# A change to a kernel

A Trainium2 kernel in Tile. Each change is traced through the code before it is run; then its result is given, and at the end why.

## The inputs

From the reference program:

~~~python
D_MODEL = 1024
BATCH = 1
SEQ = 512
DEPTH = 2
DEC_BATCH = 1
DEC_SEQ = 512
PAST_LEN = 128
N_MIXERS = 2
N_RET_LAYERS = (DEPTH + 1) // 2
N_ATT_LAYERS = DEPTH // 2
GRID_W = 64
ROPE_THETA = 10000.0
EPS = 1e-6
RET_HEADS = 4
RET_DK = D_MODEL // RET_HEADS
RET_DV = 2 * D_MODEL // RET_HEADS
RET_CHUNK = 128
RET_IN = 2 * RET_HEADS * RET_DK + 2 * RET_HEADS * RET_DV
ATT_HD = 128
ATT_Q_HEADS = D_MODEL // ATT_HD
ATT_KV_HEADS = 2
ATT_GROUP = ATT_Q_HEADS // ATT_KV_HEADS
ATT_IN = (ATT_Q_HEADS + 2 * ATT_KV_HEADS) * ATT_HD
ATT_BLOCK = 128
D_FF = 4 * D_MODEL
kernel_name = 'hybrid_retention_gqa_adaln_encoder'
_drawn_inputs = setup_inputs
def setup_inputs(seed: int = 0) -> dict:
    key = jax.random.key(seed)
    ks = jax.random.split(key, 18)
    f32 = jnp.float32
    def nrm(k, shape, fan_in):
        return jax.random.normal(k, shape, f32) * (fan_in ** -0.5)
    gam_f = 1.0 - 2.0 ** (-5.0 - np.arange(RET_HEADS))
    gam = np.stack([gam_f, gam_f[::-1]])
    base = jnp.asarray(np.log(gam / (1.0 - gam)), f32)
    ret_decay = base[None] + 0.1 * jax.random.normal(ks[9], (N_RET_LAYERS, 2, RET_HEADS), f32)
    return {
        'x_prompt': jax.random.normal(ks[0], (BATCH, SEQ, D_MODEL), f32),
        'x_sample': jax.random.normal(ks[1], (DEC_BATCH, DEC_SEQ, D_MODEL), f32),
        'c_prompt': jax.random.normal(ks[2], (BATCH, D_MODEL), f32),
        'c_sample': jax.random.normal(ks[3], (DEC_BATCH, D_MODEL), f32),
        'mod_w': nrm(ks[4], (DEPTH, D_MODEL, 6 * D_MODEL), D_MODEL),
        'mod_b': 0.02 * jax.random.normal(ks[5], (DEPTH, 6 * D_MODEL), f32),
        'norm1_g': 1.0 + 0.05 * jax.random.normal(ks[6], (DEPTH, D_MODEL), f32),
        'norm2_g': 1.0 + 0.05 * jax.random.normal(ks[7], (DEPTH, D_MODEL), f32),
        'ret_w_in': nrm(ks[8], (N_RET_LAYERS, D_MODEL, RET_IN), D_MODEL),
        'ret_decay': ret_decay,
        'ret_w_out': nrm(ks[10], (N_RET_LAYERS, RET_HEADS * RET_DV, D_MODEL), RET_HEADS * RET_DV),
        'att_w_in': nrm(ks[11], (N_ATT_LAYERS, D_MODEL, ATT_IN), D_MODEL),
        'att_q_gain': 1.0 + 0.05 * jax.random.normal(ks[12], (N_ATT_LAYERS, ATT_HD), f32),
        'att_k_gain': 1.0 + 0.05 * jax.random.normal(ks[13], (N_ATT_LAYERS, ATT_HD), f32),
        'att_w_out': nrm(ks[14], (N_ATT_LAYERS, ATT_Q_HEADS * ATT_HD, D_MODEL), ATT_Q_HEADS * ATT_HD),
        'mlp_w1': nrm(ks[15], (DEPTH, D_MODEL, D_FF), D_MODEL),
        'mlp_w2': nrm(ks[16], (DEPTH, D_FF, D_MODEL), D_FF),
        'final_g': 1.0 + 0.05 * jax.random.normal(ks[17], (D_MODEL,), f32),
    }
def setup_inputs(seed=0):
    import zlib
    import numpy as np
    out = dict(_drawn_inputs(seed))
    spreads = {}
    factors = {'att_q_gain': 8.0, 'att_k_gain': 8.0}
    for name, (base, spread) in spreads.items():
        noise = np.random.default_rng([zlib.crc32(name.encode()), seed]).standard_normal(out[name].shape)
        drawn = base * np.exp(spread * noise) if base else spread * noise
        out[name] = __import__('jax').numpy.asarray(drawn.astype(out[name].dtype))
    for name, factor in factors.items():
        out[name] = (out[name] * factor).astype(out[name].dtype)
    return out
~~~

## The kernel

This version passes the check below. Parts that the changes do not touch are left out, as marked.

~~~python
from contextlib import ExitStack, contextmanager
import concourse.bass as bass
import concourse.tile as tile
from concourse import mybir
from concourse._compat import with_exitstack
F32 = mybir.dt.float32
F32R = mybir.dt.float32r
BF16 = mybir.dt.bfloat16
I32 = mybir.dt.int32
AF = mybir.ActivationFunctionType
ALU = mybir.AluOpType
AX = mybir.AxisListType
P = 128
T = 512
KD = 8
EPS = 1e-6
ORDER_FIRST = "q0 q1 z0 q2 z1 z2 q3 z3"
ORDER = "g1 g2 g3 q0 z0 q1 z1 q2 z2 z3 q3"
PACE = 0.55
PACE_LAST = 1.0
SQ_W = 8
SQ_RAW = 3
SQ_SUM = 4
SQ_F = 15
HEADS_FIRST = 30
@with_exitstack
def kernel_body(
    ctx: ExitStack,
    tc: tile.TileContext,
    xs,
    cs,
    modw,
    modb,
    n1g,
    n2g,
    fg,
    wq0,
    wri,
    rdec,
    wro,
    wai,
    qgain,
    kgain,
    wao,
    w1,
    w2,
    ident_d,
# ... lines 48 to 51 left out
):
    nc = tc.nc
    act = nc.scalar.activation
    tt = nc.vector.tensor_tensor
# ... lines 56 to 58 left out
    strict = [True]
    def ld(dst, src):
        ins = nc.sync.dma_start(dst, src)
        if strict[0]:
            tc.keep_in_program_order(ins)
        ld.last = ins
    const = ctx.enter_context(tc.tile_pool(name="const", bufs=1))
    rp = ctx.enter_context(tc.tile_pool(name="rp", bufs=48))
    fp = ctx.enter_context(tc.tile_pool(name="fp", bufs=12))
    pp = ctx.enter_context(tc.tile_pool(name="pp", bufs=8))
    sm = ctx.enter_context(tc.tile_pool(name="sm", bufs=6))
    line = sm.tile([P, 48], F32, name="line", bufs=1)
    nc.vector.memset(line, 0.0)
    mixer = ExitStack()
    def mixer_pools(**kw):
        return [mixer.enter_context(tc.tile_pool(name=n, bufs=b, **kw)) for n, b in (("xfp", 3), ("wp", 4), ("rawp", 2))]
    xfp, wp, rawp = mixer_pools()
    dp = mixer.enter_context(tc.tile_pool(name="dp", bufs=1))
    psa = ctx.enter_context(tc.tile_pool(name="psa", bufs=4, space=bass.MemoryType.PSUM))
    dram = ctx.enter_context(tc.tile_pool(name="dram", bufs=1, space=bass.MemoryType.DRAM))
    def rtile():
        return rp.tile([P, T], F32R, tag="r", name="r")
    def sftile():
        return rp.tile([P, T], F32, tag="r", name="rs")
    def ftile():
        return fp.tile([P, T], F32, tag="f", name="f")
    def r2tile():
        return r2p.tile([P, T], F32R, tag="r2", name="r2")
    def f2tile():
        return f2p.tile([P, T], F32, tag="f2", name="f2")
    ps = {}
    @contextmanager
    def banks_of(**tags):
        with ExitStack() as st:
            for t, n in tags.items():
                ps[t] = st.enter_context(tc.tile_pool(name="ps" + t, bufs=n, space=bass.MemoryType.PSUM))
            yield
            for t in tags:
                del ps[t]
    def bank(t):
        return ps[t].tile([P, T], F32, tag=t, name="p" + t)
    def mbank():
        return bank("m") if "m" in ps else abank()
    def ptile():
        return pp.tile([P, T], F32, tag="p", name="p")
    def xtile():
        return xfp.tile([P, T], F32, tag="x", name="xf")
    def abank():
        return psa.tile([P, T], F32, tag="a", name="pa")
    def small(w):
        return sm.tile([P, w], F32, tag=f"s{w}", name=f"s{w}")
    dec = const.tile([P, 8], F32)
    lg = const.tile([P, 8], F32)
    nc.scalar.dma_start(dec, rdec.to_broadcast([P, 8]))
    ident = const.tile([P, P], F32)
    ones = const.tile([P, P], F32)
    nc.vector.memset(ones, 1.0)
    mhalf = const.tile([P, 16], F32)
    nc.vector.memset(mhalf, -0.5)
    mb_sb = const.tile([P, 96], F32)
    gn_sb = const.tile([P, 5, KD], F32)
    bg, loaded = [], []
    pace = [0.0, 0.0]
    def bg_dot():
        if loaded:
            f, hv = loaded.pop()
            f(hv)
    def bg_load():
        if bg:
            f, g = bg.pop(0)
            loaded.append((g, f()))
    def tick(ins):
        pace[1] += pace[0]
        if pace[1] >= 1.0:
            with tc.issue_after(ins.ins):
                bg_dot()
            bg_load()
            pace[1] -= 1.0
    def flush():
        while bg or loaded:
            bg_dot()
            bg_load()
    sq = {}
    def rawtile():
        return sq["p"].tile([P, 1024], F32, tag="raw", name="rawq", bufs=SQ_RAW)
    def wtile():
        return sq["p"].tile([P, T], F32R, tag="w", name="wh", bufs=SQ_W)
    def sumtile():
        return sq["s"].tile([P, T], F32, tag="sum", name="sum")
    def sqtile():
        return sq["f"].tile([P, T], F32R, tag="sf", name="sf")
    def wk(w, k):
        if isinstance(w, list):
            w, k = w[k // 4], k % 4
        return tuple(z[:, k * P:(k + 1) * P] for z in w)
    def piece(src, alloc=None):
        if sq:
            raw = rawtile()
            ld(raw, src)
            return [split(raw[:, t * T:(t + 1) * T], alloc or wtile) for t in range(2)]
        hi, lo, ins = load_piece(src)
        tick(ins)
        return hi, lo
    def load_piece(src):
        raw = rawp.tile([P, 1024], F32, tag="raw", name="raw")
        ld(raw, src)
        hi = wp.tile([P, 1024], F32R, tag="whi", name="whi")
        lo = wp.tile([P, 1024], F32R, tag="wlo", name="wlo")
        act(hi, raw, AF.Copy)
        ins = tt(lo, raw, hi.bitcast(F32), ALU.subtract)
        return hi, lo, ins
    def piece2(src, pages):
        if not pages:
            hi, lo = piece(src)
            return [(hi[:, t * T:(t + 1) * T], lo[:, t * T:(t + 1) * T]) for t in range(2)]
        raw = rawp.tile([P, 1024], F32, tag="raw", name="raw")
        ld(raw, src)
        return [split(raw[:, t * T:(t + 1) * T]) for t in range(2)]
    def mm3(ps, a, b, first, last):
        mm(ps, a[0], b[0], start=first, stop=False)
        mm(ps, a[0], b[1], start=False, stop=False)
        return mm(ps, a[1], b[0], start=False, stop=last)
    def split(src_f32, alloc=None):
        alloc = alloc or rtile
        hi, lo = alloc(), alloc()
        split.last = act(hi, src_f32, AF.Copy)
        split.dve = tt(lo, src_f32, hi.bitcast(F32), ALU.subtract)
        return hi, lo
    def rsqrt_small(v, w, pool=False):
        y = small(w)
        if pool:
            rsqrt_small.last = nc.gpsimd.tensor_tensor(y, v, mhalf[:, 0:w], ALU.pow)
            return y
        a, b = small(w), small(w)
        ts(y.bitcast(I32), v.bitcast(I32), -0.5, 1597463007.0, ALU.mult, ALU.add)
        tt(a, y, y, ALU.mult)
        stt(a, a, -0.1875, v, ALU.mult, ALU.mult)
# ... lines 196 to 200 left out
        return y
    def fetch(src, alloc=xtile, eng=nc.gpsimd):
        t = alloc()
        eng.dma_start(t, src)
        return t
    class Stats:
        def __init__(self):
            self.acc, self.n = None, 0
        def add(self, x):
            if self.acc is None:
                self.acc = ftile()
                act(self.acc, x, AF.Square)
            else:
                sq = ftile()
                act(sq, x, AF.Square)
                tt(self.acc, self.acc, sq, ALU.add)
        def diag(self, st=None, pool=False):
# ... lines 218 to 229 left out
        def spread(self, dg, sb=False):
            bc = mbank()
            mm(bc, ones, dg, start=True, stop=True)
            if not sb:
                return bc
            bs = ftile()
            act(bs, bc, AF.Copy)
            return bs
    def modulate(x, s, b, bc):
        u = ftile()
        stt(u, x, s, bc, ALU.mult, ALU.mult)
        hi, lo = rtile(), rtile()
        act(hi, u, AF.Identity, bias=b)
        modulate.last = stt(lo, u, b, hi.bitcast(F32), ALU.add, ALU.subtract)
        return hi, lo
    def modulate_pool(x, s, b, bc):
        u, full, hi, lo = ftile(), ftile(), rtile(), rtile()
        nc.gpsimd.tensor_tensor(u, x, bc, ALU.mult)
        act(hi, u, AF.Identity, bias=b, scale=s)
        act(full, u, AF.Identity, bias=b, scale=s)
        tt(lo, full, hi.bitcast(F32), ALU.subtract)
        return hi, lo
    def stats_of(tiles):
        st = Stats()
        for x in tiles:
            st.add(x)
        return st
    def modulate_keep(x, s, b, bc, dst):
        u, full, hi, lo = ftile(), ftile(), rtile(), rtile()
        stt(u, x, s, bc, ALU.mult, ALU.mult)
        act(hi, u, AF.Identity, bias=b)
        act(full, u, AF.Identity, bias=b)
        tt(lo, full, hi.bitcast(F32), ALU.subtract)
        nc.gpsimd.dma_start(dst, full)
        return hi, lo
    class Norm:
        def __init__(self, st, tiles, s, b, sb=False, pool=(), keep=None):
            self.pool, self.keep = pool, keep
            self.st, self.tiles, self.s, self.b, self.sb, self.h = st, tiles, s, b, sb, []
        def a(self):
            self.dg = self.st.diag()
        def c(self):
            self.bc = self.st.spread(self.dg, self.sb)
        def m(self, n=KD):
            for k in range(len(self.h), min(KD, len(self.h) + n)):
                a = (self.tiles(k), self.s[:, k:k + 1], self.b[:, k:k + 1], self.bc)
                if self.keep is not None:
                    self.h.append(modulate_keep(*a, self.keep[k]))
                    continue
                f = modulate_pool if k in self.pool else modulate
                self.h.append(f(*a))
        def steps(self, per=2):
            self.a()
            yield
            self.c()
            yield
            while len(self.h) < KD:
                self.m(per)
                yield
# ... lines 289 to 291 left out
    def cond(s):
        halves = []
        for hf in range(2):
            c = f2tile()
            th = f2tile()
            ld(c, cs[s:s + 1, hf * T:(hf + 1) * T].to_broadcast([P, T]))
            act(th, c, AF.Tanh, scale=0.5)
            stt(c, th, 1.0, c, ALU.add, ALU.mult)
            halves.append(c)
        return halves
    def cond_row(s):
        halves = []
        for hf in range(2):
            c, th = sftile(), sftile()
            ld(c[0:1, :], cs[s:s + 1, hf * T:(hf + 1) * T])
            act(th[0:1, :], c[0:1, :], AF.Tanh, scale=0.5)
            stt(c[0:1, :], th[0:1, :], 1.0, c[0:1, :], ALU.add, ALU.mult)
            ps = abank()
            mm(ps, ones[0:1, :], c[0:1, :], start=True, stop=True)
            w = f2tile()
            act(w, ps, AF.Copy)
            halves.append(w)
        return halves
    modc = {}
    gain_of = {(0, 1): 0, (1, 1): 1, (0, 4): 2, (1, 4): 3}
    def dot(a, w, cb, k):
        for hf in range(2):
            junk = sm.tile([P, T], BF16, tag="junk", name="junk", bufs=1)
            stt(junk, w[hf], 0.5, cb[hf], ALU.mult, ALU.mult, accum_out=a[:, 2 * k + hf:2 * k + hf + 1])
    def mod_cols(a, layer, ch, s, k0, k1):
        col = modc[layer, ch, s]
        av = a.rearrange("p (k t) -> p k t", t=2)
        c0 = layer * 48 + ch * KD
        c = col[:, k0:k1]
        tt(c, av[:, k0:k1, 0], mb_sb[:, c0 + k0:c0 + k1], ALU.add)
        tt(c, c, av[:, k0:k1, 1], ALU.add)
        gi = gain_of.get((layer, ch))
        if gi is not None:
            stt(c, c, 1.0, gn_sb[:, gi, k0:k1], ALU.add, ALU.mult)
    def new_col(layer, ch, s):
        modc[layer, ch, s] = const.tile([P, KD], F32, name=f"mc{layer}_{ch}_{s}")
    def mod_chunk(cb, layer, ch, seqs=(0, 1), alt=False):
        accs = {s: small(2 * KD) for s in seqs}
        for s in seqs:
            new_col(layer, ch, s)
        def load(k):
            get = xtile if alt and k % 2 else f2tile
            hv = [get(), get()]
            for hf in range(2):
                nc.gpsimd.dma_start(hv[hf], modw[layer, ch * KD + k][:, hf * T:(hf + 1) * T])
            return hv
        def step(k, hv):
            for s in seqs:
                dot(accs[s], hv, cb[s], k)
            if k == KD - 1:
                for s in seqs:
                    mod_cols(accs[s], layer, ch, s, 0, KD)
        for k in range(KD):
            bg.append((lambda k=k: load(k), lambda hv, k=k: step(k, hv)))
    def decay_logs():
        gs, gt = nc.gpsimd.tensor_scalar, nc.gpsimd.tensor_tensor
        a, u, w = small(8), small(8), small(8)
        gs(a, dec, -1.0, 0.0, ALU.mult, ALU.add)
        tt(a, a, dec, ALU.max)
        act(u, a, AF.Exp, scale=-1.0)
        gs(w, u, 2.0, 0.0, ALU.add, ALU.add)
        nc.vector.reciprocal(w, w)
        gt(u, u, w, ALU.mult)
        gt(w, u, u, ALU.mult)
        nc.vector.memset(a, 1.0 / 23)
        for n in range(10, -1, -1):
            gt(a, a, w, ALU.mult)
            gs(a, a, 1.0, 1.0 / (2 * n + 1), ALU.mult, ALU.add)
        gt(a, a, u, ALU.mult)
        r = small(8)
        ts(r, dec, -1.0, 0.0, ALU.mult, ALU.max)
        gs(a, a, -2.0, 0.0, ALU.mult, ALU.add)
        gt(lg, a, r, ALU.subtract)
    strip_pool = [None]
    def decay_strip(h, alloc=None):
        get = ld if alloc else nc.gpsimd.dma_start
        alloc = alloc or ftile
        d = dp.tile([P, 896], F32, tag="d", name="dstrip")
        for hf in range(2):
            sl = slice(hf * 448, (hf + 1) * 448)
            a, b = alloc(), alloc()
            get(a[:, 0:448], posneg[0][:, sl])
            get(b[:, 0:448], posneg[1][:, sl])
            nc.gpsimd.tensor_scalar(a[:, 0:448], a[:, 0:448], lg[:, h:h + 1], 0.0, ALU.mult, ALU.add)
            nc.gpsimd.tensor_scalar(b[:, 0:448], b[:, 0:448], lg[:, 4 + h:5 + h], 0.0, ALU.mult, ALU.add)
            strip_pool[0] = nc.gpsimd.tensor_tensor(d[:, sl], a[:, 0:448], b[:, 0:448], ALU.add)
            act(d[:, sl], d[:, sl], AF.Exp)
        return d
    class Ret:
        def __init__(self, s, x, h):
            self.s, self.x, self.h = s, x, h
        def rope(self, a, b):
            t1, t2 = ftile(), ftile()
            tt(t1, a, rope_c, ALU.mult)
            tt(t2, b, rope_s, ALU.mult)
            tt(t1, t1, t2, ALU.subtract)
            ra = split(t1)
            t3, t4 = ftile(), ftile()
            tt(t3, a, rope_s, ALU.mult)
            tt(t4, b, rope_c, ALU.mult)
            tt(t3, t3, t4, ALU.add)
            return [ra, split(t3)]
# ... lines 399 to 412 left out
        def v_piece(self, n, i, banks):
            w = piece(wri[n, 4 + i])
            for t in range(2):
                k = 2 * i + t
                wv = (w[0][:, t * T:(t + 1) * T], w[1][:, t * T:(t + 1) * T])
                self.v_kt(banks, k, wv)
        def v_kt(self, banks, k, wv):
            for j in range(4):
                hj = tuple(z[:, j * P:(j + 1) * P] for z in self.h[k])
                mm3(banks[j], hj, wv, k == 0, k == KD - 1)
        def v(self, n):
            banks = [abank() for _ in range(4)]
            for i in range(4):
                self.v_piece(n, i, banks)
            self.vv = [split(b) for b in banks]
        def scores(self, n, d):
            self.st = []
            for l in range(4):
                ps = mbank()
                for e in range(2):
                    kl = tuple(z[:, l * P:(l + 1) * P] for z in self.k[e])
                    mm3(ps, kl, self.q[e], e == 0, e == 1)
                w = ftile()
                o = 384 - 128 * l
                stt(w, ps, 0.0625, d[:, o:o + T], ALU.mult, ALU.mult)
                self.st.append(split(w))
        def g_mm(self, n, e, alloc):
            w = piece(wri[n, 8 + e])
            ps = alloc()
            for k in range(KD):
                sl = slice(k * P, (k + 1) * P)
                mm3(ps, (w[0][:, sl], w[1][:, sl]), self.h[k], k == 0, k == KD - 1)
            return ps
        def g_ev(self, e, ps):
            if e == 0:
                self.g2 = []
            g2 = ftile()
            act(g2, ps, AF.Tanh, scale=0.5)
            stt(g2, g2, 1.0, ps, ALU.add, ALU.mult)
            self.g2.append(g2)
        def g(self, n, es):
            for e in es:
                self.g_ev(e, self.g_mm(n, e, mbank))
        def y(self, n):
# ... lines 457 to 474 left out
            for j in range(4):
                t = ftile()
                act(t, banks[j], AF.Identity, bias=nb[:, j:j + 1], scale=r[:, j:j + 1])
                self.t.append(t)
        def tz(self, es):
            if es[0] == 0:
                self.z = []
            for e in es:
                ps = mbank()
                for j in range(4):
                    nc.tensor.transpose(ps[:, j * P:(j + 1) * P], self.t[j][:, e * P:(e + 1) * P], ident)
                w = ftile()
                stt(w, ps, 0.5, self.g2[e], ALU.mult, ALU.mult)
                self.z.append(split(w))
                self.last = split.last
        def out(self, n, after=None):
            g1 = modc[0, 2, self.s]
            for i in range(4):
                w = piece(wro[n, i])
                for t in range(2):
                    o = 2 * i + t
                    ps = mbank()
                    for k in range(4):
                        sl = slice((t * 4 + k) * P, (t * 4 + k + 1) * P)
                        mm3(ps, (w[0][:, sl], w[1][:, sl]), self.z[k], k == 0, k == 3)
                    stt(self.x[o], ps, g1[:, o:o + 1], self.x[o], ALU.mult, ALU.add)
                    if after is not None:
                        after(o)
    class Mlp:
        def __init__(self, L):
            self.L, self.x, self.h, self.hh = L, [None, None], [None, None], [[], []]
        def w1(self, g, f):
            return piece(w1[self.L, g * 4 + f])
        def w2(self, g, i, alloc=None):
            return piece(w2[self.L, g, i], alloc)
        def up(self, w, s):
            ps = mbank()
            for k in range(KD):
                mm3(ps, wk(w, k), self.h[s][k], k == 0, k == KD - 1)
            r = ftile()
            act(r, ps, AF.Relu)
            stt(r, ps, 0.0, r, ALU.max, ALU.mult)
            self.hh[s].append(split(r))
        def down(self, w, i, s, after=None):
            x, g2 = self.x[s], modc[self.L, 5, s]
            for t in range(2):
                o = 2 * i + t
                ps = mbank()
                for k in range(4):
                    mm3(ps, wk(w, t * 4 + k), self.hh[s][k], k == 0, k == 3)
                stt(x[o], ps, g2[:, o:o + 1], x[o], ALU.mult, ALU.add)
                if after is not None:
                    after(o)
        def downs_stream(self, g, s, buf, st):
            g2 = modc[self.L, 5, s]
            for i in range(4):
                w = self.w2(g, i)
                for t in range(2):
                    o = 2 * i + t
                    xo = fetch(buf[o])
                    ps = mbank()
                    for k in range(4):
                        sl = slice((t * 4 + k) * P, (t * 4 + k + 1) * P)
                        mm3(ps, (w[0][:, sl], w[1][:, sl]), self.hh[s][k], k == 0, k == 3)
                    stt(xo, ps, g2[:, o:o + 1], xo, ALU.mult, ALU.add)
                    st.add(xo)
                    nc.gpsimd.dma_start(buf[o], xo)
                yield
        def group(self, g):
            self.hh = [[], []]
            for f in range(4):
                w = self.w1(g, f)
                for s in range(2):
                    self.up(w, s)
            for i in range(4):
                w = self.w2(g, i)
                for s in range(2):
                    self.down(w, i, s)
        def ups(self, g, s, fs):
            if fs[0] == 0:
                self.hh[s] = []
            for f in fs:
                self.up(self.w1(g, f), s)
        def downs(self, g, s, after=None):
            for i in range(4):
                self.down(self.w2(g, i), i, s, after)
                yield
    def product(ps, w, form, first):
        n = len(form)
        for k in range(n):
            a, b = wk(w, k), form[k]
            more = dict(skip_group_check=not first)
            mm(ps, a[0], b[0], start=first and k == 0, stop=False, **more)
            mm(ps, a[0], b[1], start=False, stop=False, **more)
            mm(ps, a[1], b[0], start=False, stop=k == n - 1, **more)
    def seven(load1, load2, form, done):
# ... lines 571 to 574 left out
        A = abank()
# ... lines 576 to 580 left out
        B = mbank()
# ... lines 582 to 594 left out
        Y = mbank()
# ... lines 596 to 609 left out
    def in_turn(units, after):
        units = list(units)
        def go(n, *js):
            for j in js:
                if 0 <= n < len(units):
                    run(units[n], 1)
                    after(n, j)
        for n in range(len(units) + 1):
            go(n, 1, 2)
            go(n - 1, 4)
# ... lines 620 to 622 left out
    def combine(b11, b12, b21, b22, get, over=False):
        t1, t2 = get(), get()
        t3, t4 = (b12, b21) if over else (get(), get())
        tt(t1, b11, b12, ALU.subtract)
        stt(t2, t1, -1.0, b22, ALU.mult, ALU.subtract)
        tt(t3, b22, b12, ALU.subtract)
        stt(t4, t2, -1.0, b21, ALU.mult, ALU.subtract)
        return {5: t1, 6: t2, 7: t3, 4: t4}
    class Wide:
        def __init__(self, m, hpark, hhpark, place):
            self.m, self.hpark, self.hhpark, self.place, self.b = m, hpark, hhpark, place, []
        def h_fetch(self, k):
            self.b.append([fetch(self.hpark[s][kt], ftile) for kt in (k, k + 4) for s in range(2)])
        def h_forms(self, k):
            m = self.m
            if k == 0:
                self.f = {i: [] for i in (1, 2, 3, 4, 5, 6, 7)}
            for i, t in combine(*self.b.pop(0), ftile, True).items():
                self.f[i].append(split(t, self.place(i, k)))
            self.f[1].append(m.h[0][k])
            self.f[2].append(m.h[0][k + 4])
            self.f[3].append(m.h[1][k + 4])
        def up(self, f0, f1, n, whole):
            m, out = self.m, self.hhpark[n]
            u = {}
            def put(i, t):
                nc.gpsimd.dma_start(out[i - 1], t)
            def done(i, ps):
                if i == 1:
                    u[1] = ftile()
                    act(u[1], ps, AF.Copy)
                elif i == 2:
                    tt(u[1], ps, u[1], ALU.add)
                    b = ptile()
                    act(u[1], u[1], AF.Relu)
                    act(b, u[1], AF.Square)
                    u[11] = b
                    put(1, b)
                elif i == 6:
                    u[2] = ftile()
                    act(u[2], ps, AF.Copy)
                elif i == 5:
                    u[5] = ps
                elif i == 7:
                    c = ftile()
                    act(c, ps, AF.Copy)
                    tt(c, u[5], c, ALU.add)
                    b = ptile()
                    stt(b, c, 0.0, c, ALU.min, ALU.mult)
                    u[22] = b
                    put(3, b)
                elif i == 4:
                    r, b = ftile(), ptile()
                    act(r, ps, AF.Relu, scale=-1.0)
                    act(b, r, AF.Square)
                    u[21] = b
                    put(2, b)
                else:
                    tt(u[2], ps, u[2], ALU.add)
                    b = ptile()
                    stt(b, u[2], 0.0, u[2], ALU.max, ALU.mult)
                    if not whole:
                        put(4, b)
                        return
                    for i, t in combine(u[11], b, u[21], u[22], ftile).items():
                        put(i, t)
            L = m.L
            return seven(lambda t: ld(t, w1[L, f0]), lambda t: ld(t, w1[L, f1]),
                         lambda i: self.f[i], done)
        def fetch_form(self, src, j):
            tiles = []
            for k in range(4):
                hi, lo = self.place(j, k)(), self.place(j, k)()
                nc.gpsimd.dma_start(lo.bitcast(F32), src(k))
                tiles.append((hi, lo))
            def cut():
                for hi, lo in tiles:
                    raw = lo.bitcast(F32)
                    act(hi, raw, AF.Copy)
                    tt(lo, raw, hi.bitcast(F32), ALU.subtract)
            return tiles, cut
        def down(self, c, g, i):
            m = self.m
            L = m.L
            def form(j):
                return self.forms[c][j]
            def add(ps, s, t, neg):
                o = 2 * i + t
                x, gate = m.x[s][o], (self.neg if neg else lambda s: modc[L, 5, s])(s)
                stt(x, ps, gate[:, o:o + 1], x, ALU.mult, ALU.add)
            def done(j, ps):
                if j in (1, 2):
                    add(ps, 0, 0, False)
                elif j in (6, 3):
                    add(ps, 1, 0, False)
                elif j in (7, 5):
                    add(ps, 1, 1, True)
                else:
                    add(ps, 0, 1, True)
            def load(t):
                return lambda r: ld(r.rearrange("p (g c) -> p g c", g=2),
                                    w2[L, g:g + 2, i][:, :, t * T:(t + 1) * T].rearrange("g p c -> p g c"))
            return seven(load(0), load(1), form, done)
        def neg(self, s):
            return self.ng[s]
        def negate(self):
            self.ng = []
            for s in range(2):
                t = const.tile([P, KD], F32, name=f"ng{self.m.L}_{s}")
                ts(t, modc[self.m.L, 5, s], -1.0, None, ALU.mult)
                self.ng.append(t)
    def wide_mlp(wide, m):
        pairs = [(8 * c + k + 4, 8 * c + k + 8) for c in range(3) for k in range(4)] + [(28, 29), (30, 31)]
        units = [wide.up(f0, f1, n, n < 12) for n, (f0, f1) in enumerate(pairs)]
        first = len(units)
        units += [wide.down(c, 1 + 2 * c, i) for c in range(3) for i in range(4)]
        wide.forms = [{}, {}, {}]
        late = []
        m.x, m.hh = [[], []], [[], []]
        def fetch_x(i):
            for s, alloc in ((0, ftile), (1, ptile)):
                m.x[s] += [fetch(park[s][2 * i + t], alloc) for t in range(2)]
        def after(n, j):
            for e in late:
                e[0] -= 1
            if late and late[0][0] <= 0:
                late.pop(0)[1]()
            if n == first - 1 and j == 6:
                fetch_x(0)
            if n == first and j == 5:
                fetch_x(1)
            if first < n < first + 3 and j == 1:
                fetch_x(n - first + 1)
            c, i = divmod(n - first + 1, 4)
            if i or not 0 <= c < 4:
                return
            if c < 3:
                wide.forms[c][j], cut = wide.fetch_form(lambda k: wide.hhpark[4 * c + k][j - 1], j)
            elif j < 3:
                s = j - 1
                m.hh[s], cut = wide.fetch_form(
                    lambda k: wide.hhpark[12 + k // 2][(0, 3, 1, 2)[2 * (k % 2) + s]], 1)
            else:
                return
            late.append([3, cut])
        in_turn(units, after)
        while late:
            late.pop(0)[1]()
    wide_pools = ExitStack()
    def wide_stage(m, st1):
        mixer.close()
        sq["f"] = wide_pools.enter_context(tc.tile_pool(name="sf", bufs=SQ_F, reuse_waits="tile"))
        sq["s"] = wide_pools.enter_context(tc.tile_pool(name="su", bufs=SQ_SUM, reuse_waits="tile"))
        sq["p"] = wide_pools.enter_context(tc.tile_pool(name="sq", bufs=1, reuse_waits="tile"))
        nm = Norm(st1, lambda k: m.x[1][k], modc[m.L, 4, 1], modc[m.L, 3, 1], True, keep=hparks[m.L][1])
        m.h[1] = nm.h
        wide = Wide(m, hparks[m.L], hhparks[m.L], lambda i, k: sqtile if i == 6 or (i == 5 and k < 3) else rtile)
        wide.negate()
        d = m.downs(0, 0, lambda o: nc.gpsimd.dma_start(park[0][o], m.x[0][o]))
        run(d, 1)
        nm.a()
        run(d, 1)
# ... lines 785 to 789 left out
        wide.h_fetch(0)
        m.ups(0, 1, [0])
        wide.h_fetch(1)
        m.ups(0, 1, [1])
        wide.h_forms(0)
        m.ups(0, 1, [2])
        wide.h_fetch(2)
        m.ups(0, 1, [3])
        wide.h_forms(1)
        d = m.downs(0, 1, lambda o: nc.gpsimd.dma_start(park[1][o], m.x[1][o]))
        run(d, 1)
        wide.h_fetch(3)
# ... lines 802 to 806 left out
    def attn_tables():
# ... lines 808 to 811 left out
        for i, gain in enumerate((qgain, kgain)):
            gb = sm.tile([P, P], F32, tag="gb", name="gb", bufs=1)
# ... lines 814 to 816 left out
            else:
                c2, s2 = ct, st_
            v4 = lambda t: t.rearrange("p (j d) -> p j d", d=P)
            tt(v4(c2), v4(ct), gb.unsqueeze(1).to_broadcast([P, 4, P]), ALU.mult)
            for lo in (0, 64):
# ... lines 822 to 826 left out
    class Att:
        def __init__(self, s, h, tabs):
            self.s, self.h, self.tabs = s, h, tabs
            self.qT, self.pend, self.o, self.rq = {}, {}, [], {}
        def proj(self, c):
# ... lines 832 to 845 left out
            ssq = small(n)
            raw = []
            for j in range(4):
                t = ftile()
                act(t, banks[j], AF.Copy)
                raw.append(t)
            for j in range(4):
                sq = ftile()
                for i in range(nh):
                    act(sq[:, i * P:(i + 1) * P], raw[j][:, i * P:(i + 1) * P], AF.Square,
                        accum_out=ssq[:, j * nh + i:j * nh + i + 1])
            v = small(n)
            ts(v, ssq, 1.0 / P, EPS, ALU.mult, ALU.add)
            r = rsqrt_small(v, n)
            ct, st_ = self.tabs[1 if c == 2 else 0]
            q3 = lambda t: t[:, 0:nw].rearrange("p (h d) -> p h d", d=P)
            if c == 2:
                self.v = []
                for jj in range(2):
                    hi, lo = rtile(), rtile()
                    for t in range(2):
                        src = raw[2 * jj + t][:, 256:512]
                        dst = slice(t * 256, (t + 1) * 256)
                        act(hi[:, dst], src, AF.Copy)
                        tt(lo[:, dst], src, hi[:, dst].bitcast(F32), ALU.subtract)
                    self.v.append((hi, lo))
            else:
                rq = const.tile([P, n], F32, name=f"rq{self.s}_{c}")
# ... lines 874 to 877 left out
            for j in range(4):
                if j == 2:
                    yield
                qn, t1 = raw[j], ftile()
                if c == 2:
                    rb = r[:, j * nh:(j + 1) * nh].unsqueeze(2).to_broadcast([P, nh, P])
# ... lines 884 to 901 left out
        def soft(self, n):
            qT = self.qT.pop((n // 4, n % 4))
            kT = self.qT[(2, n // 4)]
            ps_ = []
            for j in range(4):
# ... lines 907 to 913 left out
                sumv = small(1)
                act(p, ps, AF.Exp, bias=mx, scale=rq, accum_out=sumv)
                rc = small(1)
                nc.vector.reciprocal(rc, sumv)
                if j % 4:
                    act(p, p, AF.Copy, scale=rc)
                else:
                    ts(p, p, rc, None, ALU.mult)
# ... lines 922 to 938 left out
        def heads(self):
            with tc.high_priority(HEADS_FIRST):
                self.soft(0)
            for n in range(8):
                if n < 7:
                    with tc.high_priority(HEADS_FIRST):
                        self.soft(n + 1)
                yield
                with tc.high_priority(HEADS_FIRST):
                    self.pv(n)
                yield
        def out(self, src, dst, st):
            g1 = modc[1, 2, self.s]
            for o in range(KD):
                w = piece(wao[o])
                xo = fetch(src[o])
                ps = mbank()
                for k in range(KD):
                    sl = slice(k * P, (k + 1) * P)
                    mm3(ps, (w[0][:, sl], w[1][:, sl]), self.o[k], k == 0, k == KD - 1)
                stt(xo, ps, g1[:, o:o + 1], xo, ALU.mult, ALU.add)
                st.add(xo)
                self.last = nc.gpsimd.dma_start(dst[o], xo)
                yield
    def run(g, n=None):
        while n is None or n > 0:
            try:
                next(g)
            except StopIteration:
                return
            if n is not None:
                n -= 1
    def weave(main, fill):
        for _ in main:
            run(fill, 1)
    psm_ctx = banks_of(m=4)
    psm_ctx.__enter__()
    hparks = [[dram.tile([KD, P, T], F32, name=f"hpark{L}_{i}") for i in range(2)] for L in range(2)]
    hhparks = [[dram.tile([7, P, T], F32, name=f"hhpark{L}_{i}") for i in range(14)] for L in range(2)]
    park = [dram.tile([KD, P, T], F32, name=f"park{i}") for i in range(4)]
    f2_ctx = tc.tile_pool(name="f2p", bufs=8)
    f2p = f2_ctx.__enter__()
    x0 = [ptile() for _ in range(KD)]
    cb = [cond_row(0), None]
    for k in range(KD):
        ld(x0[k], xs[0][k])
    ld(ident, ident_d)
    r = Ret(0, x0, [])
    ma = {ch: small(2 * KD) for ch in (0, 1)}
    for ch in (0, 1):
        new_col(0, ch, 0)
    mw = {}
    def mods_load(*ks):
        for k in ks:
            for ch in (1, 0):
                mw[k, ch] = [sftile(), sftile()]
                for hf in range(2):
                    ld(mw[k, ch][hf], modw[0, ch * KD + k][:, hf * T:(hf + 1) * T])
    def mods_dots(k):
        for ch in (1, 0):
            dot(ma[ch], mw.pop((k, ch)), cb[0], k)
        for ch in (1, 0):
            mod_cols(ma[ch], 0, ch, 0, k, k + 1)
    st0 = stats_of(x0)
    mods_load(0)
# ... lines 1004 to 1010 left out
    for i in range(4):
        for t in range(2):
            k = 2 * i + t
            sc, sh = modc[0, 1, 0][:, k:k + 1], modc[0, 0, 0][:, k:k + 1]
            if t == 0 and i:
                wq = piece2(wq0[i], i == 3)
                wv = piece2(wri[0, 4 + i], i == 3)
                if i < 3:
                    mods_load(k + 2, k + 3)
            if k == 0:
                r.h.append(modulate(x0[k], sc, sh, bc))
                bs = ftile()
                act(bs, bc, AF.Copy)
                mods_dots(1)
                wv = piece2(wri[0, 4], False)
                mods_load(2, 3)
            else:
                xb, full = sftile(), sftile()
                if k <= 3:
                    nc.gpsimd.tensor_tensor(xb, x0[k], bs, ALU.mult)
                else:
                    tt(xb, x0[k], bs, ALU.mult)
                hi, lo = rtile(), rtile()
                act(hi, xb, AF.Identity, bias=sh, scale=sc)
                act(full, xb, AF.Identity, bias=sh, scale=sc)
                modulate.last = tt(lo, full, hi.bitcast(F32), ALU.subtract)
                r.h.append((hi, lo))
            if k < KD - 2:
                with tc.issue_after(modulate.last.ins):
                    mods_dots(k + 2)
            if k == 7:
                with tc.issue_after(st0.rs.ins):
                    decay_logs()
            if k == KD - 1:
# ... lines 1045 to 1064 left out
    r.g_ev(2, g2)
    with tc.issue_after(split.dve.ins), tc.issue_after(first_ld.ins):
        cb[1] = cond(1)
    mod_chunk(cb, 0, 2, (0,), True)
    pace[0] = 1.0
    mlps = [Mlp(0), Mlp(1)]
    m = mlps[0]
    for step in range(8):
        s, n = divmod(step, 4)
        nm = None
        r.scores(n, strip)
        if step == 3:
            with tc.issue_after(first_pool.ins):
                s1 = stats_of(fetch(xs[1][k]) for k in range(KD))
            nm = Norm(s1, lambda k: fetch(xs[1][k]),
                      modc[0, 1, 1], modc[0, 0, 1], True)
            r1 = Ret(1, None, nm.h)
        if step == 7:
            nm = Norm(stats_of(fetch(park[0][k]) for k in range(KD)), lambda k: fetch(park[0][k]),
                      modc[0, 4, 0], modc[0, 3, 0], True, keep=hparks[0][0])
            m.h[0] = nm.h
        if step > 0:
            r.v(n)
        if nm is not None:
            nm.a()
        r.g(n, [0] if step else [3])
        if nm is not None:
            nm.c()
        r.y(n)
        if nm is not None:
            nm.m()
        if step < 7:
            strip = decay_strip((n + 1) % 4)
        if step == 7:
            r.g(n, [1, 2, 3])
        if step < 7:
            nxt = r1 if step == 3 else r
            n1 = (n + 1) % 4
            for t in (ORDER if step else ORDER_FIRST).split():
                i = int(t[1])
                if t[0] == "q":
                    nxt.qk(n1, i)
                elif t[0] == "z":
                    r.tz([i])
                else:
                    r.g(n, [i])
            if step == 0:
                flush()
                mod_chunk(cb, 0, 1, (1,))
                mod_chunk(cb, 0, 0, (1,))
                pace[0] = PACE
            if step == 2:
                flush()
                mod_chunk(cb, 0, 2, (1,))
                for ch in (4, 3, 5):
                    mod_chunk(cb, 0, ch)
                for ch in (1, 0, 2, 3, 4, 5):
                    mod_chunk(cb, 1, ch)
                pace[0] = PACE_LAST
            if step == 3:
                while len(bg) > 71 or (loaded and len(bg) == 72):
                    bg_dot()
                    bg_load()
            if step == 6:
                while len(bg) > 47 or (loaded and len(bg) == 48):
                    bg_dot()
                    bg_load()
            if step == 3:
                r.out(n, lambda o: nc.gpsimd.dma_start(park[0][o], x0[o]))
                r1.x = [fetch(xs[1][k], ptile) for k in range(KD)]
                r = r1
            else:
                r.out(n)
        else:
            m.x[1] = r.x
            m.ups(0, 0, [0])
            r.tz([0, 1])
            m.ups(0, 0, [1])
            r.tz([2, 3])
            m.ups(0, 0, [2])
            st1 = Stats()
            r.out(n, lambda o: st1.add(r.x[o]))
            with tc.issue_after(r.last.ins):
                m.x[0] = [fetch(park[0][k], ftile, nc.scalar) for k in range(KD)]
            m.ups(0, 0, [3])
            flush()
    f2_ctx.__exit__(None, None, None)
    wide_stage(m, st1)
    st = [Stats(), Stats()]
    def parker(s):
        def after(o):
            st[s].add(m.x[s][o])
            nc.gpsimd.dma_start(park[s][o], m.x[s][o])
        return after
    run(m.downs(7, 0, parker(0)))
    nm = Norm(st[0], lambda k: m.x[0][k], modc[1, 1, 0], modc[1, 0, 0], True)
    d = m.downs(7, 1, parker(1))
    run(d, 1)
    nm.a()
    run(d, 1)
    nm.c()
    nm.m(4)
    run(d, 1)
    nm.m()
    run(d)
    wide_pools.close()
    sq.clear()
    xfp, wp, rawp = mixer_pools(reuse_waits="tile")
    r2p = mixer.enter_context(tc.tile_pool(name="r2p", bufs=8, reuse_waits="tile"))
    psm_ctx.__exit__(None, None, None)
    pst_ctx = banks_of(s=2, t=2)
    pst_ctx.__enter__()
    tabs = attn_tables()
    a0 = Att(0, nm.h, tabs)
    nm1 = Norm(st[1], lambda k: fetch(park[1][k]), modc[1, 1, 1], modc[1, 0, 1], True)
    a1 = Att(1, nm1.h, tabs)
    p2, p0, p1 = a0.proj(2), a0.proj(0), a0.proj(1)
    q2, q0, q1 = a1.proj(2), a1.proj(0), a1.proj(1)
    def part(g, n):
        for _ in range(n):
            run(g, 1)
            yield
    def zipped(g, h):
        for _ in range(3):
            run(h, 1)
            yield
            run(g, 1)
            yield
        run(g)
        run(h, 1)
        yield
    run(p2, 4)
    run(zipped(p2, p0))
    run(zipped(p0, p1))
    def fill():
        yield from p1
        yield from nm1.steps(4)
        yield from part(q2, 4)
        yield from zipped(q2, q0)
    f = fill()
    weave(a0.heads(), f)
    run(f)
    m = mlps[1]
    st = [Stats(), Stats()]
    with tc.issue_after(a0.last.ins):
        run(q0)
    o0 = a0.out(park[0], park[2], st[0])
    run(q1, 4)
    run(o0, 1)
    run(q1, 1)
    run(o0, 1)
    run(q1)
    nm = Norm(st[0], lambda k: fetch(park[2][k]), modc[1, 4, 0], modc[1, 3, 0], True, keep=hparks[1][0])
    m.h[0] = nm.h
    def fill():
        yield from o0
        yield from nm.steps(4)
        for f in range(4):
            m.ups(0, 0, [f])
            yield
    f = fill()
    weave(a1.heads(), f)
    run(f)
    run(a1.out(park[1], park[3], st[1]))
    with tc.issue_after(a1.last.ins):
        m.x[0] = [fetch(park[2][k], ftile) for k in range(KD)]
        m.x[1] = [fetch(park[3][k], ptile) for k in range(KD)]
    pst_ctx.__exit__(None, None, None)
    psm_ctx = banks_of(m=4)
    psm_ctx.__enter__()
    wide_stage(m, st[1])
    def finish(s, st):
        dg = st.diag()
        yield
        bc = st.spread(dg)
        for k in range(KD):
            stt(m.x[s][k], m.x[s][k], gn_sb[:, 4, k:k + 1], bc, ALU.mult, ALU.mult)
            nc.scalar.dma_start(outs[s][k], m.x[s][k])
    st = [Stats(), Stats()]
    run(m.downs(7, 0, lambda o: st[0].add(m.x[0][o])))
    f = finish(0, st[0])
    ws = [m.w2(7, i, rtile) for i in range(4)]
    lead = [f]
    x, g2 = m.x[1], modc[1, 5, 1]
    def last_downs(b0, b1, prev=None):
        hs, nb = slice(b0 * P, b1 * P), b1 - b0
        H = nb * P
        acc = ftile()
        vs = [mbank() for _ in range(nb)]
        for o in range(KD):
# ... lines 1255 to 1261 left out
            if 0 < o < KD - 1:
                tt(acc[:, 0:H], acc[:, 0:H], sq[:, 0:H], ALU.add)
            if o == KD - 2 or o == KD - 1:
                src = acc if o == KD - 2 else sq
                for b in range(nb):
                    mm(vs[b][:, 0:1], src[:, b * P:(b + 1) * P], ones[:, 0:1],
                       start=o == KD - 2, stop=o == KD - 1)
            if prev and o >= 2:
                run(prev, 1)
            if lead and o in (2, 4):
                run(lead[0], 1)
        if prev:
# ... lines 1274 to 1282 left out
    def last_out(hs, dg):
        bc = mbank()
        H = hs.stop - hs.start
        mm(bc[:, 0:H], ones, dg[:, 0:H], start=True, stop=True)
        for k in range(KD):
            if k % 2 == 0:
                yield
            stt(x[k][:, hs], x[k][:, hs], gn_sb[:, 4, k:k + 1], bc[:, 0:H], ALU.mult, ALU.mult)
            nc.scalar.dma_start(outs[1][k][:, hs], x[k][:, hs])
    a = last_downs(0, 2)
    run(lead.pop())
    b = last_downs(2, 4, last_out(*a))
    run(last_out(*b))
    wide_pools.close()
    psm_ctx.__exit__(None, None, None)
def _rope_consts():
    import numpy as np
    row = np.repeat(np.arange(8, dtype=np.float32), 64)
    col = np.tile(np.arange(64, dtype=np.float32), 8)
    def angles(nf):
        inv = np.float32(10000.0) ** (-np.arange(nf, dtype=np.float32) / np.float32(nf))
        return np.concatenate([row[:, None] * inv[None], col[:, None] * inv[None]], axis=1)
# ... lines 1305 to 1313 left out
def _layout(inp):
    import numpy as np
    A = {k: np.asarray(v) for k, v in inp.items()}
    def ftiles(w):
        k, f = w.shape
        return w.reshape(k // 128, 128, f // 128, 128).transpose(2, 1, 0, 3).reshape(f // 128, 128, k)
    def rows2(w):
        return w.reshape(4, 2, 128, 512).transpose(0, 2, 1, 3).reshape(4, 128, 1024)
    def down(w):
        g = w.shape[0] // 512
        return w.reshape(g, 4, 128, 4, 2, 128).transpose(0, 3, 2, 4, 1, 5).reshape(g, 4, 128, 1024)
    def halves(n):
        q = n // 4
        return np.concatenate([np.arange(0, q), np.arange(2 * q, 3 * q), np.arange(q, 2 * q), np.arange(3 * q, n)])
# ... lines 1328 to 1340 left out
    rope_r, rope_a, posneg = _rope_consts()
    cols = lambda g: g.reshape(-1, 128).T
    return {
        "xs": np.stack([A["x_prompt"][0].T.reshape(8, 128, 512), A["x_sample"][0].T.reshape(8, 128, 512)]),
# ... lines 1345 to 1365 left out
def kernel(**inputs):
# ... lines 1367 to 1373 left out
    for name, a in _layout(inputs).items():
        a = _np.ascontiguousarray(a)
        arrays[f"in_{name}_dram"] = a
        args.append(nc.dram_tensor(f"in_{name}_dram", a.shape, _mybir.dt.from_np(a.dtype), kind="ExternalInput").ap())
    out = nc.dram_tensor("out_0_dram", (2, 8, 128, 512), F32, kind="ExternalOutput").ap()
# ... lines 1379 to 1385 left out
~~~

## The check

Each version is built for the chip and then run in the instruction-level simulator with its race detector on. The run must end, and the outputs must be finite and agree with the reference within bounds. A version can fail by a data race, a semaphore race, a deadlock, NaN or inf, wrong values, a read of memory that it has not written, or a refusal by the build. The simulator fills memory that was never written with NaN and refuses most reads of bytes that still belong to an earlier tile. Tile gives a tile its slot at its first write; tiles of one tag take their slots in the order in which the code first writes them, while other ready work may be reordered; a deadlock over slots is found when the kernel is built. The race detector takes semaphore waits and drains, with what follows from them, as order. Queue order serves between TensorE's matmuls and transposes, except in the row-tile case below; on another engine it does not order a compute instruction's write after an earlier compute instruction's read, whatever the distance. It also counts as data races, when nothing orders them, two engines on one PSUM bank and 32-partition quadrant, reads included; two matmuls from different row tiles of one tiling mode into one bank and quadrant; and two Pool instructions in which different Q7 cores both read or both write the same 16 partitions, the cores being counted from each operand's start partition. A wait on an engine's compute instruction covers its earlier compute instructions. Most reads of SBUF or PSUM bytes last written under another tensor's name are refused, padding included.

## Change 1, to the kernel above

~~~diff
--- before.py
+++ after.py
@@ -16,8 +16,7 @@
 EPS = 1e-6
 ORDER_FIRST = "q0 q1 z0 q2 z1 z2 q3 z3"
 ORDER = "g1 g2 g3 q0 z0 q1 z1 q2 z2 z3 q3"
-PACE = 0.55
-PACE_LAST = 1.0
+PACE = 0.88
 SQ_W = 8
 SQ_RAW = 3
 SQ_SUM = 4
@@ -121,12 +120,16 @@
     pace = [0.0, 0.0]
     def bg_dot():
         if loaded:
-            f, hv = loaded.pop()
+            f, hv, _ = loaded.pop(0)
             f(hv)
     def bg_load():
-        if bg:
-            f, g = bg.pop(0)
-            loaded.append((g, f()))
+        while bg and (not loaded or (len(loaded) == 1 and loaded[0][2] != bg[0][2])):
+            f, g, home = bg.pop(0)
+            loaded.append((g, f(), home))
+    def bg_until(n):
+        while len(bg) + len(loaded) > n:
+            bg_dot()
+            bg_load()
     def tick(ins):
         pace[1] += pace[0]
         if pace[1] >= 1.0:
@@ -135,9 +138,7 @@
             bg_load()
             pace[1] -= 1.0
     def flush():
-        while bg or loaded:
-            bg_dot()
-            bg_load()
+        bg_until(0)
     sq = {}
     def rawtile():
         return sq["p"].tile([P, 1024], F32, tag="raw", name="rawq", bufs=SQ_RAW)
@@ -165,7 +166,8 @@
         hi = wp.tile([P, 1024], F32R, tag="whi", name="whi")
         lo = wp.tile([P, 1024], F32R, tag="wlo", name="wlo")
         act(hi, raw, AF.Copy)
-        ins = tt(lo, raw, hi.bitcast(F32), ALU.subtract)
+        ins = act(lo, raw, AF.Copy, scale=-1.0)
+        nc.gpsimd.dma_start(lo, src, accum_op=ALU.add)
         return hi, lo, ins
     def piece2(src, pages):
         if not pages:
@@ -347,7 +349,7 @@
                 for s in seqs:
                     mod_cols(accs[s], layer, ch, s, 0, KD)
         for k in range(KD):
-            bg.append((lambda k=k: load(k), lambda hv, k=k: step(k, hv)))
+            bg.append((lambda k=k: load(k), lambda hv, k=k: step(k, hv), alt and k % 2))
     def decay_logs():
         gs, gt = nc.gpsimd.tensor_scalar, nc.gpsimd.tensor_tensor
         a, u, w = small(8), small(8), small(8)
@@ -732,7 +734,9 @@
                 ts(t, modc[self.m.L, 5, s], -1.0, None, ALU.mult)
                 self.ng.append(t)
     def wide_mlp(wide, m):
-        pairs = [(8 * c + k + 4, 8 * c + k + 8) for c in range(3) for k in range(4)] + [(28, 29), (30, 31)]
+        pairs = [(8 * c + k + 4, 8 * c + k + 8) for c in range(3) for k in range(4)]
+        if m.L:
+            pairs += [(28, 29), (30, 31)]
         units = [wide.up(f0, f1, n, n < 12) for n, (f0, f1) in enumerate(pairs)]
         first = len(units)
         units += [wide.down(c, 1 + 2 * c, i) for c in range(3) for i in range(4)]
@@ -754,7 +758,10 @@
             if first < n < first + 3 and j == 1:
                 fetch_x(n - first + 1)
             c, i = divmod(n - first + 1, 4)
-            if i or not 0 <= c < 4:
+            if j == 3 and n >= first + 8 and m.L == 0:
+                for o in (2 * (n - first - 8), 2 * (n - first - 8) + 1):
+                    nc.gpsimd.dma_start(park[1][o], m.x[1][o])
+            if i or not 0 <= c < 3 + m.L:
                 return
             if c < 3:
                 wide.forms[c][j], cut = wide.fetch_form(lambda k: wide.hhpark[4 * c + k][j - 1], j)
@@ -1112,23 +1119,18 @@
                 flush()
                 mod_chunk(cb, 0, 1, (1,))
                 mod_chunk(cb, 0, 0, (1,))
-                pace[0] = PACE
-            if step == 2:
-                flush()
                 mod_chunk(cb, 0, 2, (1,))
                 for ch in (4, 3, 5):
                     mod_chunk(cb, 0, ch)
                 for ch in (1, 0, 2, 3, 4, 5):
                     mod_chunk(cb, 1, ch)
-                pace[0] = PACE_LAST
+                pace[0] = PACE
+            if step == 2:
+                bg_until(80)
             if step == 3:
-                while len(bg) > 71 or (loaded and len(bg) == 72):
-                    bg_dot()
-                    bg_load()
+                bg_until(72)
             if step == 6:
-                while len(bg) > 47 or (loaded and len(bg) == 48):
-                    bg_dot()
-                    bg_load()
+                bg_until(48)
             if step == 3:
                 r.out(n, lambda o: nc.gpsimd.dma_start(park[0][o], x0[o]))
                 r1.x = [fetch(xs[1][k], ptile) for k in range(KD)]
@@ -1156,17 +1158,17 @@
             st[s].add(m.x[s][o])
             nc.gpsimd.dma_start(park[s][o], m.x[s][o])
         return after
+    m.ups(7, 0, [0, 1, 2, 3])
     run(m.downs(7, 0, parker(0)))
     nm = Norm(st[0], lambda k: m.x[0][k], modc[1, 1, 0], modc[1, 0, 0], True)
-    d = m.downs(7, 1, parker(1))
-    run(d, 1)
+    m.ups(7, 1, [0])
     nm.a()
-    run(d, 1)
+    m.ups(7, 1, [1])
     nm.c()
+    m.ups(7, 1, [2])
     nm.m(4)
-    run(d, 1)
+    m.ups(7, 1, [3])
     nm.m()
-    run(d)
     wide_pools.close()
     sq.clear()
     xfp, wp, rawp = mixer_pools(reuse_waits="tile")
@@ -1197,6 +1199,12 @@
     run(zipped(p2, p0))
     run(zipped(p0, p1))
     def fill():
+        ds = m.downs_stream(7, 1, park[1], st[1])
+        for i in range(4):
+            run(ds, 1)
+            yield
+            run(p1, 1)
+        run(ds)
         yield from p1
         yield from nm1.steps(4)
         yield from part(q2, 4)
~~~

### Trace

1. The hunks in order.
 - `PACE` becomes 0.88 and `PACE_LAST` goes.
 - `bg_dot`, `bg_load`, `bg_until`, `flush`: `loaded` becomes a FIFO of triples with a "home"; tags `f2` (8 slots) and `x` (3 slots).
 - `load_piece`: `lo` is now an ACT copy by -1, followed by an accumulating DMA from GpSimd; tags `raw`, `whi`, `wlo`.
 - `mod_chunk`: a third tuple entry, `alt and k % 2`.
 - `wide_mlp`: layer 0 has 12 pairs instead of 14, writes `park[1]` from `after`, and fetches no `hh`.
 - Main loop: all 96 background items are queued after step 0, with limits 80, 72 and 48.
 - After `wide_stage`: `m.ups(7, 0, ...)` and `m.ups(7, 1, ...)` are added; `m.downs(7, 1)` goes.
 - `fill`: `m.downs_stream(7, 1, park[1], st[1])` is added.

2. Background queue. In the alternating chunk the homes run 0, 1, 0, 1. The first `bg_load` takes k=0 (two `f2`) and k=1 (two `x`), then stops at length 2. `loaded.pop(0)` dots k=0, after which k=2 differs from home 1 and is loaded. So each home has one item in flight: two of the three `x` slots and two `f2` slots. The conditioning tiles `cb[0]` and `cb[1]` hold four `f2`, and the two `th` tiles are short-lived. The last item k=7 is dotted last, so `mod_cols` sees complete sums. In chunks without `alt` every home is False, and one item is in flight. No slot is overrun.

3. Are the modulation columns written before their reads? There are 24 items for chunks 1, 0, 2 of sequence 1, then 24 for chunks 4, 3, 5, then 48 for layer 1: 96. `bg_until(80)` at step 2 completes 16, which are chunks 1 and 0; step 3 reads them in `nm.m()`. `bg_until(72)` completes chunk 2 for `r.out` of step 4. `bg_until(48)` at step 6 completes chunks 4, 3, 5 before step 7. The last `flush()` comes before `f2_ctx.__exit__`. The `small(16)` accumulators take slots at their first dot, at most two being live per chunk. This is settled by the three counts.

4. `load_piece`. `hi` is the rounding of `raw`, and `lo` first holds its negative; adding `src` gives `raw - hi`, the old value. DMAs issued from GpSimd may accumulate and cast, and the Trainium skill, on DMA, says both belong to that path and that a float32r destination always casts. The accumulate reads its destination, so it must follow the ACT write; both name the tile `lo`, so Tile orders them, and it also orders the matmul reads after the DMA. The skill does not say whether one DMA may both accumulate and cast to float32r; that remains a small risk. `tick(ins)` now hangs on an ACT instruction, while the dots run on VectorE, so no edge is added there; data dependences still order those dots.

5. `wide_mlp` for layer 0: `first` is 12 and there are 24 units. At n=11 the forms of c=0 read `hhpark` 0..3; at n=15, 4..7; at n=19, 8..11. Unit 11 writes the last of these before n=19. At n=23, c is 3 and the function returns, so `m.hh` stays `[[], []]`. `ups` with `fs[0]` of 0 resets the list itself, and `ups(..., [1])` onwards appends. `w1` returns a list under `sq`, and `wk` handles lists.

6. The write of `park[1]` at j == 3, for n = 20..23, stores `m.x[1][2i]` and `m.x[1][2i+1]`. Products 6, 3, 7 and 5 update sequence 1. Whether 3 comes last depends on the left-out part of `in_turn`; no guess is made.

7. Who holds what `m.ups(7, s, ...)` reads? `up` runs `mm3(ps, wk(w, k), self.h[s][k], ...)` for all eight k. So all of `m.h[0]` and `m.h[1]` are now read after `wide_stage`. Each entry is a `(hi, lo)` pair from `modulate_keep`, which calls `rtile()` twice: 8 × 2 × 2 = 32 tiles of tag `r`. The pool is `rp`, `bufs=48`. Before the change, the last readers of these tiles were the up units, through `f[1]`, `f[2]`, `f[3]`, and nothing read `m.h` in layer 0 after that.

8. Question: do 32 held tiles leave room for the wide forms? `h_forms` splits forms 4, 5, 6, 7 for four k, two tiles each: 32 tiles. `place` sends form 6 (8 tiles) and form 5 with k < 3 (6 tiles) to `sqtile`, which is 14 of 15. The rest, 8 + 8 + 2 = 18, go to `rtile`. Every up unit reads all of them, so they live together.
 - Before: `f` keeps `m.h[0]` whole (16) and `m.h[1][4..7]` (8); `m.h[1][0..3]` is free once `m.ups(0, 1, [3])` is done. 24 + 18 = 42, within 48.
 - After: `m.h[1][0..3]` is also needed by `m.ups(7, 1, ...)`. 32 + 18 = 50, above 48.

9. The down stage is tighter. `fetch_form` takes eight tiles for each of seven forms, 56 per c, of which 14 go to `sqtile`, so 42 go to `rtile`. All four units of one c read all seven forms, so they are wanted together. Before, the h tiles were released as the up units ended, and 42 fitted. Now 32 remain held, leaving 16 slots. 32 + 42 = 74.

10. Can the held tiles be released earlier? Their last readers are the matmuls of `m.ups(7, ...)`. Those allocate `hh` tiles with `split`, also tag `r`, and tiles of one tag are first written in code order, so those first writes come behind the writes of the forms. The forms wait for a slot of `m.h`; the `m.h` tiles wait for the group-7 matmuls; those need PSUM banks drained into `hh` tiles, which wait behind the forms. Even the one pass over `m.ups(7, 0, [0])` cannot free a tile, since the f = 1, 2, 3 passes read the same h. That is a closed cycle. Only a refetch of `m.h` inside the left-out lines of `wide_stage` could break it; the diff shows no hunk there, the printed assignments set `m.h[0]` and `m.h[1]` only from `nm.h`, and the earlier layer-0 code had no later use for such a copy.

11. Remaining places. In `fill`, `downs_stream` runs after `sq.clear()`, so `piece` gives a pair, which its slicing expects. `run(ds)` finishes before `nm1.steps(4)` reads `park[1]`. `m` and `st` are rebound only after `run(f)`. For layer 1 the pairs stay 14 and `c < 4`, as before.

12. Weighing. The queue rewrite and the accumulating DMA hold on the printed lines, apart from the unanswered accumulate-and-cast question and the place of j = 3. The demand on tag `r` is met on every schedule: 50 tiles, then 74, against 48 slots, with the release behind later work. The forecast is a slot deadlock in the layer-0 wide stage, found when the kernel is built.

Verdict before the run: it deadlocks (chance of passing: 13 in 100).

### Result

The version deadlocked.

~~~text
DeadlockException: Deadlock detected!
Tile gb_13894 (needed by I-13895, InstDMACopy from kernel.py::821) is waiting for a slot of tag 'gb' (without tag= or offset=, a tile's tag is its name) of pool 'sm' (bufs=1); all of that tag's slots are held by gb_13887.
Tile r_9174 (needed by I-9176, InstActivation from kernel.py::186) is waiting for a slot of tag 'r' (without tag= or offset=, a tile's tag is its name) of pool 'rp' (bufs=48); all of that tag's slots are held by r_7908, r_7909, r_7919, r_7920, r_7930, r_7931, r_7941, r_7942, r_7952, r_7953, r_7963, r_7964, r_7974, r_7975, r_7985, r_7986, r_8660, r_8661, r_8669, r_8670, r_8678, r_8679, r_8687, r_8688, r_8736, r_8737, r_8745, r_8746, r_8754, r_8755, r_8763, r_8764, r_8924, r_8925, r_8928, r_8929, r_9038, r_9039, r_9042, r_9043, r_9108, r_9109, r_9112, r_9113, r_9162, r_9163, r_9170, r_9171.
Tile sum_9598 (needed by I-9621, InstTensorTensor from kernel.py::594) is waiting for a slot of tag 'sum' (without tag= or offset=, a tile's tag is its name) of pool 'su' (bufs=4); all of that tag's slots are held by sum_9436, sum_9596, sum_9597, sum_9599.
Tile rawq_9693 (needed by I-9695, InstDMACopy from kernel.py::60) is waiting for a slot of tag 'raw' of pool 'sq' (bufs=3); all of that tag's slots are held by rawq_9530, rawq_9531, rawq_9692.
Tile wh_9622 (needed by I-9624, InstActivation from kernel.py::186) is waiting for a slot of tag 'w' of pool 'sq' (bufs=8); all of that tag's slots are held by wh_9413, wh_9414, wh_9508, wh_9509, wh_9575, wh_9576, wh_9602, wh_9603.
If the tiles on a line above must be live at the same time, raise bufs= for their tag or give some of them another tag.
  line 1387, in kernel: with _tile.TileContext(nc) as tc:
~~~

## Trying a fix

Steps 7, 8 and 10 found it: `r_9174` is the 17th form tile for `rp`, whose 48 slots hold 32 `m.h` tiles and 16 form tiles; 50 are wanted. The added `m.ups(7, ...)` calls need fresh copies, fetched from `hparks[0]` after `wide_stage`.

~~~diff
--- before.py
+++ after.py
@@ -1159,7 +1159,9 @@
             nc.gpsimd.dma_start(park[s][o], m.x[s][o])
         return after
+    m.h[0] = [split(fetch(hparks[0][0][k], ptile)) for k in range(KD)]
     m.ups(7, 0, [0, 1, 2, 3])
     run(m.downs(7, 0, parker(0)))
     nm = Norm(st[0], lambda k: m.x[0][k], modc[1, 1, 0], modc[1, 0, 0], True)
+    m.h[1] = [split(fetch(hparks[0][1][k], ptile)) for k in range(KD)]
     m.ups(7, 1, [0])
     nm.a()
~~~

The old `m.h` tiles end with their wide products, so 42 of 48 slots suffice as before. `modulate_keep` stored `full`, so `split` rebuilds the same pairs. Afterwards `r` needs 16 + 8 for `m.h[1]` and `m.hh[1]` and 16 for `nm.h`: 40. Remaining risks are the eight `m.hh[1]` tiles held into the attention, whose lines are partly left out, and the accumulating DMA into float32r, which the deadlock hid. A pass is somewhat likelier than not. Chance of passing: 60 in 100.

The patched version passed the check.

The pass confirms that the refetch cures the slot deadlock and keeps the whole change; the patched version was not run on a chip. It gives up nothing but 16 further loads and splits. The run also admits the held `m.hh[1]` tiles and the accumulating DMA. One correction: "end with their wide products" fails for `m.h[1][0..3]`, whose old tiles end with `m.ups(0, 1, [3])`.

## Why change 1 failed

The message shows that a tile waits while all slots of its tag are held; a slot comes free only after the last use of its tile. Before the change, layer 0 read no `m.h` entry after its up units, so the wide stage released those tiles part-way. With the refetch, the late units read other tiles, first written behind the forms.

On a chip. The build stops while the instructions are being ordered, so no program exists and nothing reaches a chip.

The trace in hindsight. The forecast was right, by the right cause; step 8 decided it.

Step 7 is false where it says "the last readers of these tiles were the up units": for the eight tiles of `m.h[1][0..3]` it was `m.ups(0, 1, [3])`, as step 8 itself uses. Step 10 is false in "Only a refetch of `m.h` inside the left-out lines of `wide_stage` could break it": the patched version refetches after `wide_stage`. Step 10 is also false where it says that the group-7 matmuls "need PSUM banks drained into `hh` tiles": `up` drains its bank into `r`, an `ftile()`, before `split` takes the `hh` tiles. Those matmuls wait because their weights take tag `w` behind `wh_9622`, which the message shows waiting for a slot. Step 12's "74" was never reached; the build stuck on the forms of the up units.

Step 6 could largely have been settled from `Wide.up`: in `done`, product 7 reads `u[5]`, and product 3 reads `u[2]` and `u[22]`, which products 6 and 7 set, so 3 follows 5, 6 and 7. That `after` is called for the same products in the same order rests on left-out lines of `seven` and `in_turn`. The patched version keeps that write of `park[1]` and passes. Step 4's doubt about an accumulating, casting DMA is settled for the check, since the patched version keeps that DMA.

To carry over. When a change adds a read, after a stage, of tiles that used to come free before or during it, count their slots, each once, through the whole stage together with its other live tiles of the same tag. Compare the peak with `bufs`, and check whether the new reader's work waits behind that stage. If a stored copy exists, the late reader can fetch it into tiles first written after the stage.
